# A change to a kernel

A Trainium2 kernel in Tile for eight cores. Each change is traced through the code before it is run; then its result is given, and at the end why.

## The inputs

From the reference program:

~~~python
D_MODEL = 1024
BATCH = 1
SEQ = 256
DEPTH = 2
MIX_WIDTH = 2 * D_MODEL
HEAD_DIM = 128
HGRN_WIDTH = MIX_WIDTH // 2
NSA_WIDTH = MIX_WIDTH - HGRN_WIDTH
HGRN_HEADS = HGRN_WIDTH // HEAD_DIM
NSA_HEADS = NSA_WIDTH // HEAD_DIM
NSA_KV_GROUPS = 2
NSA_HEADS_PER_GROUP = NSA_HEADS // NSA_KV_GROUPS
KV_WIDTH = NSA_KV_GROUPS * HEAD_DIM
N_BRANCHES = 3
HGRN_CHUNK = 64
CMP_BLOCK = 32
CMP_STRIDE = 16
SEL_BLOCK = 64
N_SELECT = 16
WINDOW = 512
Q_BLOCK = 128
ROPE_THETA = 500000.0
ROT_DIM = HEAD_DIM // 4
NORM_EPS = 1e-6
FORCE_SCORE = 1e4
IN_SPLITS = (HGRN_WIDTH, HGRN_WIDTH, HGRN_WIDTH, HGRN_WIDTH,
             NSA_WIDTH, KV_WIDTH, KV_WIDTH, KV_WIDTH, KV_WIDTH, KV_WIDTH, KV_WIDTH,
             NSA_HEADS * N_BRANCHES, NSA_WIDTH)
IN_COLS = sum(IN_SPLITS)
kernel_name = "hgrn2_nsa_parallel_hybrid"
_drawn_inputs = setup_float32
def setup_float32(seed: int = 0) -> dict:
    key = jax.random.key(0)
    k = jax.random.split(key, 16)
    def nrm(kk, shape, scale):
        return jax.random.normal(kk, shape, jnp.float32) * scale
    L, D = CMP_BLOCK, HEAD_DIM
    return {
        "x": nrm(k[0], (BATCH, SEQ, D_MODEL), 1.0),
        "pre_norm": 1.0 + nrm(k[1], (DEPTH, D_MODEL), 0.02),
        "post_norm": 1.0 + nrm(k[2], (DEPTH, D_MODEL), 0.02),
        "w_in": nrm(k[3], (DEPTH, D_MODEL, IN_COLS), D_MODEL ** -0.5),
        "hgrn_lb_logits": nrm(k[4], (DEPTH, HGRN_WIDTH), 0.5),
        "hgrn_out_norm": 1.0 + nrm(k[5], (DEPTH, HEAD_DIM), 0.02),
        "cmp_pos_k": nrm(k[6], (DEPTH, L, D), 0.1),
        "cmp_w1_k": nrm(k[7], (DEPTH, L * D, D), (L * D) ** -0.5),
        "cmp_b1_k": nrm(k[8], (DEPTH, D), 0.01),
        "cmp_w2_k": nrm(k[9], (DEPTH, D, D), D ** -0.5),
        "cmp_pos_v": nrm(k[10], (DEPTH, L, D), 0.1),
        "cmp_w1_v": nrm(k[11], (DEPTH, L * D, D), (L * D) ** -0.5),
        "cmp_b1_v": nrm(k[12], (DEPTH, D), 0.01),
        "cmp_w2_v": nrm(k[13], (DEPTH, D, D), D ** -0.5),
        "w_out": nrm(k[14], (DEPTH, MIX_WIDTH, D_MODEL), MIX_WIDTH ** -0.5),
    }
def setup_float32(seed=0):
    import zlib
    import numpy as np
    out = dict(_drawn_inputs(seed))
    spreads = {}
    factors = {'cmp_pos_k': 8.0, 'cmp_b1_k': 64.0, 'cmp_b1_v': 8.0}
    for name, (base, spread) in spreads.items():
        noise = np.random.default_rng([zlib.crc32(name.encode()), seed]).standard_normal(out[name].shape)
        drawn = base * np.exp(spread * noise) if base else spread * noise
        out[name] = __import__('jax').numpy.asarray(drawn.astype(out[name].dtype))
    for name, factor in factors.items():
        out[name] = (out[name] * factor).astype(out[name].dtype)
    return out
def setup_inputs():
    return {k: jnp.asarray(v).astype(jnp.bfloat16) for k, v in setup_float32(0).items()}
~~~

## The kernel

This version passes the check below. Parts that the changes do not touch are left out, as marked.

~~~python
import numpy as np
import ml_dtypes
from concourse import mybir
import concourse.bass as bass
A = mybir.AluOpType
AF = mybir.ActivationFunctionType
AX = mybir.AxisListType
BF = mybir.dt.bfloat16
F32 = mybir.dt.float32
F16 = mybir.dt.float16
GROUPS = [list(range(8))]
EPS = 1e-6
SCALE = 128 ** -0.5
EMAX = 1e18
LEVELS = [64, 32, 16, 8, 4, 2, 1]
def input_shard_spec():
    return {"hgrn_lb_logits": (None, ("core_a", "core_b", "hbm")),
            "x": (None, ("core_a", "core_b", "hbm"), None)}
def _consts():
    bf = ml_dtypes.bfloat16
    c = {}
    c["ident"] = np.eye(128, dtype=np.float32).astype(bf)
# ... lines 23 to 25 left out
    for r in range(8):
        for p in range(16):
            for q in range(8):
                f8[r * 16 + p, q, p * 8 + q] = 1
    c["fold"] = f8.astype(bf)
    g = np.zeros((128, 128), np.float32)
    idx = np.arange(128)
# ... lines 33 to 42 left out
    for r in range(8):
        if (r // 2) in (0, 2):
            kv[r, 0], kv[r, 1] = cs[:, 0], cs[:, 1]
            kv[r, 1, 0:16] *= -1
        else:
            kv[r, 0] = 1.0
    c["ropekv"] = kv
# ... lines 50 to 62 left out
    return {
        "pg": g.view(bf),
        "pa": np.concatenate([c["ident"], rp.astype(bf), np.eye(128).astype(np.float16).view(bf),
                              (s <= t).astype(np.float16).view(bf), c["cmask"].reshape(128, -1)], 1),
        "fold": c["fold"].reshape(128, -1),
        "ropekv": c["ropekv"],
        "ropeq": c["ropeq"],
    }
def kernel(tc, ins, outs):
    nc = tc.nc
    V, S, T, G = nc.vector, nc.scalar, nc.tensor, nc.gpsimd
# ... lines 74 to 76 left out
    with tc.sbuf_pool(name="cst", bufs=1) as cp, tc.sbuf_pool(name="wts", bufs=1) as wp, \
# ... lines 78 to 80 left out
        def b1(shape, dt=F32, name="b1"):
            return p1.tile(shape, dt, name=name, tag="b1")
        def load_const(name, shape, dt, eng):
            t = cp.tile(shape, dt, name="c_" + name)
            eng.dma_start(out=t[:], in_=cn[name][:])
            return t
        def gvec(ap, name, eng):
            t = cp.tile([128, 256], BF, name=name)
            eng.dma_start(out=t[:], in_=ap.rearrange("(q f) -> q f", q=4).unsqueeze(0).to_broadcast((32, 4, 256)))
            return t
        S.preload_act_table_set("natural_log_exp_and_others")
        W = [dict(), dict()]
        gpre = [None, None]
        gpost = [None, None]
        C = {}
        wshape = {"cmp": [128, 8, 128], "w1": [128, 2, 8, 128], "w2": [128, 2, 128], "wo": [128, 2, 1024]}
        for l in range(2):
            W[l]["sm"] = wp.tile([128, 262], BF, name=f"sm{l}")
            W[l]["Z"] = wp.tile([128, 2, 256], BF, name=f"Z{l}")
            for nm in ("f", "cmp", "kv", "w1", "q", "nq", "i", "hz", "nz", "w2", "wo"):
                W[l][nm] = wp.tile(wshape.get(nm, [128, 8, 128]), BF, name=f"w{nm}{l}")
        wcols = {"f": (128, 1024), "kv": (128, 5632), "q": (128, 0), "nq": (128, 4096), "i": (128, 2048),
                 "hz": (128, 3072), "nz": (128, 6680)}
        def wcol(dst, l, off, n):
            nc.sync.dma_start(out=dst, in_=w_in[l, :, bass.ds(off, n)].rearrange("(k p) c -> p k c", p=128))
        def load_w(l, names):
            w = W[l]
            g, dq = pid % 2, pid // 2
            for nm in names:
                if nm in wcols:
                    wcol(w[nm][:], l, pid * wcols[nm][0] + wcols[nm][1], 128)
                elif nm == "cmp":
                    wcol(w["cmp"][:, :, 0:32], l, g * 128 + dq * 32 + 5120, 32)
                    wcol(w["cmp"][:, :, 32:64], l, g * 128 + dq * 32 + 5376, 32)
                elif nm == "gt":
                    wcol(w["cmp"][:, :, 64:67], l, pid * 3 + 6656, 3)
                elif nm == "w1":
                    for kd, pn in enumerate(("cmp_w1_k", "cmp_w1_v")):
                        for lq in range(4):
                            src = ins[pn][l, lq * 1024:(lq + 1) * 1024, :].rearrange("(j d) h -> d j h", j=8)
                            nc.sync.dma_start(out=w["w1"][lq * 32:lq * 32 + 32, kd], in_=src[bass.ds(dq * 32, 32)])
                elif nm == "w2":
                    nc.sync.dma_start(out=w["w2"][:, 0], in_=ins["cmp_w2_k"][l])
                    nc.sync.dma_start(out=w["w2"][:, 1], in_=ins["cmp_w2_v"][l])
                else:
                    for hf in range(2):
                        nc.sync.dma_start(out=w["wo"][:, hf], in_=ins["w_out"][l, bass.ds(pid * 128 + 1024 * hf, 128), :])
        def gate_load(l, nm, src):
            t = W[l][nm]
            d = t[0:1, 0, 0, 0:1] if nm == "w1" else t[0:1, 0, 0:1]
            G.tensor_copy(d, src)
        def load_small(l, eng):
            w = W[l]
            dq = pid // 2
            sm = w["sm"]
            w["pos"] = sm[0:8, 0:256].rearrange("j (k q d) -> j k q d", k=2, q=4)
            w["b1"], w["gh"], w["lbt"] = sm[:, 256:258], sm[:, 258:259], sm[:, 259:261]
            for kd, nm in enumerate(("cmp_b1_k", "cmp_b1_v")):
                eng.dma_start(out=w["b1"][:, kd:kd + 1], in_=ins[nm][l].unsqueeze(1))
            eng.dma_start(out=w["gh"], in_=ins["hgrn_out_norm"][l].unsqueeze(1))
            for kd, nm in enumerate(("cmp_pos_k", "cmp_pos_v")):
                eng.dma_start(out=w["pos"][:, kd],
                              in_=ins[nm][l, :, bass.ds(dq * 32, 32)].rearrange("(q j) d -> j q d", q=4))
            if l == 1:
                for ll in range(2):
                    eng.dma_start(out=w["lbt"][:, ll:ll + 1], in_=ins["hgrn_lb_logits"][ll].unsqueeze(1))
        xo = sb.tile([128, 256], BF, name="xo")
        nc.sync.dma_start(out=xo[:], in_=x[0].flatten().rearrange("(p f) -> p f", p=128))
        gsum = load_const("pg", [128, 256], BF, nc.scalar)[:].bitcast(F32)
        gpre[0] = gvec(ins["pre_norm"][0], "gpre0", nc.scalar)
        pa = load_const("pa", [128, 448], BF, nc.scalar)
        pid = nc.partition_id()
        ident, rot = pa[:, 0:128], pa[0:32, 128:160]
# ... lines 154 to 156 left out
        zdum = cp.tile([128, 512], BF, name="zdum")
        V.memset(zdum[:], 0.0)
        epst = cp.tile([128, 1], F32, name="epst")
        V.memset(epst[:], EPS)
        for l in range(2):
            V.memset(W[l]["cmp"][:, :, 67:96], 0.0)
        load_w(0, ("f", "cmp"))
        load_small(0, nc.gpsimd)
        ropekv = cp.tile([128, 256], F32, name="ropekv")
        C["ones"] = cp.tile([128, 128], BF, name="ones")
        V.memset(C["ones"][:], 1.0 / 128)
        C["mseg"] = cp.tile([128, 9, 128], F16, name="mseg")
        C["amask"] = cp.tile([128, 5, 128], BF, name="amask")
        C["causal"] = cp.tile([128, 128], BF, name="causal")
        Abig = cp.tile([128, 2, 128], BF, name="Abig")
        V.memset(Abig[:], 0.0)
        def loads_b(src):
            gate_load(0, "kv", src)
            load_w(0, ("kv", "gt"))
            for cc_ in range(2):
                nc.sync.dma_start(out=ropekv[96 * cc_:96 * cc_ + 32, :],
                                  in_=cn["ropekv"][bass.ds(pid, 1), cc_].rearrange("a p t -> p (a t)"))
            load_w(0, ("w1",))
            C["ropeq"] = load_const("ropeq", [32, 512], F32, nc.sync)[:].rearrange("p (c t) -> p c t", c=2)
            load_w(0, ("q", "w2"))
            C["fold"] = load_const("fold", [128, 1024], BF, nc.sync)[:].rearrange("p (q m) -> p q m", q=8)
        def loads_c(src):
            gate_load(0, "nq", src)
            load_w(0, ("nq", "i", "nz", "hz", "wo"))
            gpost[0] = gvec(ins["post_norm"][0], "gpost0", nc.sync)
            gpre[1] = gvec(ins["pre_norm"][1], "gpre1", nc.sync)
            load_w(1, ("w2", "w1", "f"))
        def loads_d(src):
            gate_load(1, "cmp", src)
            load_w(1, ("cmp", "gt", "kv", "q", "nq"))
        def loads_e(src):
            gate_load(1, "i", src)
            load_w(1, ("i", "hz", "nz"))
        def loads_f(src):
            gate_load(1, "wo", src)
            load_w(1, ("wo",))
            gpost[1] = gvec(ins["post_norm"][1], "gpost1", nc.sync)
        after_h = [loads_b, loads_e]
        after_snd = [loads_c, loads_f]
        after_y = [loads_d, None]
        def prep_masks():
            ms = C["mseg"]
            V.tensor_scalar(ms[:, 0], upto, -1.0, 1.0, A.mult, A.add)
            for n, m in enumerate(LEVELS):
                u = upto.rearrange("p (b t) -> p b t", t=2 * m)
                V.tensor_tensor(ms[:, n + 1].rearrange("p (b t) -> p b t", t=2 * m), u,
                                u[:, :, m - 1:m].to_broadcast((128, 64 // m, 2 * m)), A.not_equal)
            V.tensor_copy(ms[:, 8], upto)
        def prep_masks2():
            V.tensor_tensor(C["causal"][:], upto, identh, A.subtract)
            V.tensor_scalar(C["causal"][:], C["causal"][:], 1e30, None, A.mult)
            am = C["amask"]
            V.memset(am[:, 0:4], 0.0)
            for n, m in enumerate((8, 4, 2, 1)):
                u = upto.rearrange("p (b t) -> p b t", t=2 * m)
                o = am[:, n].rearrange("p (b t) -> p b t", t=2 * m)
                nb = 64 // m
                V.tensor_copy(o[:, 0:1, m:2 * m], u[:, 0:1, m - 1:m].to_broadcast((128, 1, m)))
                V.tensor_tensor(o[:, 1:nb, m:2 * m], u[:, 1:nb, m - 1:m].to_broadcast((128, nb - 1, m)),
                                u[:, 0:nb - 1, 2 * m - 1:2 * m].to_broadcast((128, nb - 1, m)), A.subtract)
            V.tensor_copy(am[:, 4], ident)
        def prep_rot(l):
            w = W[l]
            eng = V if l else G
            eng.tensor_copy(w["cmp"][:, :, 96:112], w["kv"][:, :, 16:32])
            eng.tensor_copy(w["cmp"][:, :, 112:128], w["kv"][:, :, 0:16])
        def prep_pos(l):
            w = W[l]
            pt = b1([128, 2, 8], BF, name="post")
            for kd in range(2):
                T.transpose(pt[:, kd], w["sm"][0:8, 128 * kd:128 * kd + 128], ident[0:8, 0:8])
            w["zp"] = cp.tile([128, 2, 8], BF, name=f"zp{l}")
            V.tensor_copy(w["zp"][:], pt[:])
        def prep_cmp(l):
            w = W[l]
            hp0 = b1([128, 2], name="hp0")
            for kd in range(2):
                for j in range(8):
                    T.matmul(hp0[:, kd:kd + 1], lhsT=w["w1"][:, kd, j], rhs=w["zp"][:, kd, j:j + 1], start=(j == 0), stop=(j == 7))
            w["hp0"] = hp0
            if l == 0:
                prep_cb(l)
        def prep_cb(l):
            w, hp0 = W[l], W[l]["hp0"]
            w["cb"] = cp.tile([128, 2], F32, name=f"cb{l}")
            V.scalar_tensor_tensor(w["cb"][:], w["b1"], 0.25, hp0[:], A.mult, A.add)
        def prep_w2(l):
            w = W[l]
            w["w2r"] = cp.tile([128, 32], BF, name=f"w2r{l}")
            V.tensor_scalar(w["w2r"][:, 0:16], w["w2"][:, 0, 16:32], -1.0, None, A.mult)
            V.tensor_copy(w["w2r"][:, 16:32], w["w2"][:, 0, 0:16])
            w["ghf"] = cp.tile([128, 1], F32, name=f"ghf{l}")
            V.tensor_copy(w["ghf"][:], w["gh"])
        def prep_lb():
            lb = cp.tile([128, 1], F32, name="lb")
            V.tensor_tensor(lb[:], W[1]["lbt"][:, 0:1], W[1]["lbt"][:, 1:2], A.subtract)
            S.activation(lb[:], lb[:], AF.Exp)
            V.tensor_scalar(lb[:], lb[:], 1.0, None, A.add)
            W[1]["lb"] = cp.tile([128, 1], F32, name="lbi")
            V.reciprocal(W[1]["lb"][:], lb[:])
        def stat(src, name, ss, junk=None):
            junk = junk or sb.tile([128, 256], F32, name=name + "j", tag="junk", bufs=2)
            S.activation(junk[:], src, AF.Square, accum_out=ss)
        def stat_sum(ss, name, n=1):
            ms = b1([128, n], name=name + "ms")
            T.matmul(ms[:], lhsT=gsum, rhs=ss, start=True, stop=True)
            return ms
        def rstd(ms, name, bias=None, mid=None):
            ln = sb.tile([128, 1], F32, name=name + "ln", tag="ln", bufs=2)
            S.activation(ln[:], ms, AF.Ln, bias=epst[:] if bias is None else bias)
            if mid:
                mid()
            rs = sb.tile([128, 1], F32, name=name + "rs", tag="rs", bufs=3)
            S.activation(rs[:], ln[:], AF.Exp, scale=-0.5)
            return rs
        def keep_warm(n):
            dm = b1([128, 512], name="warm")
            for _ in range(n):
                T.matmul(dm[:], lhsT=zdum[:, 0:128], rhs=zdum[:], start=True, stop=True)
        def gather_h(xg, rs, l):
            h = sb.tile([128, 256], BF, name="h")
            V.tensor_scalar(h[:], xg, rs[:], None, A.mult)
            hs = sb.tile([128, 256], BF, name=f"hs{l}")
            for j, cpy in enumerate((V.tensor_copy, S.copy)):
                hp = b1([128, 128], BF, name="hp")
                T.transpose(hp[:], h[:, 128 * j:128 * j + 128], ident)
                cpy(hs[:].rearrange("p (j q c) -> p j q c", q=4, j=2)[:, j], hp[:].rearrange("p (c q) -> p q c", q=4))
            ha = sb.tile([128, 8, 256], BF, name=f"ha{l}")
# ... lines 290 to 295 left out
            after_h[l](hs[0:1, 0:1])
            keep_warm(8 if l else 9)
            prep_rot(l)
            if l == 0:
                prep_masks()
            return ha
        def proj_T(ps, wt, ha, ks=range(8), cols=slice(0, 128)):
            for n in ks:
                k = 2 * (n % 4) + n // 4
                T.matmul(ps.rearrange("p (R c) -> p R c", R=8), lhsT=wt[:, k, cols], rhs=ha[:, :, 32 * n:32 * n + 32],
                         start=(n == 0), stop=(n == 7))
        def layer(l, ha):
            w = W[l]
            Z = w["Z"]
            pf = b1([128, 256], name="pf")
            proj_T(pf[:], w["f"], ha)
            e = sb.tile([128, 256], F32, name="fe")
            nlf = sb.tile([128, 256], F16, name="nlf")
            S.activation(e[:], pf[:], AF.Exp, scale=-1.0)
            V.tensor_scalar(e[:], e[:], EMAX, None, A.min)
            pcm = b1([128, 256], name="pcm")
            pk = b1([128, 256], name="pk")
            sndf = sb.tile([128, 158], F32, name=f"snd{l}")
            snd = sndf[:].bitcast(BF)
            cz = sb.tile([64, 256], BF, name="cz")
            gts = sb.tile([128, 256], F16, name="gts")
            kr1 = sb.tile([32, 256], F32, name="kr1")
            kr2 = sb.tile([32, 256], F32, name="kr2")
            if l == 0:
                proj_T(pcm[0:64, :], w["cmp"], ha, cols=slice(0, 64))
                S.copy(cz[:], pcm[0:64, :])
                S.activation(nlf[:], e[:], AF.Ln, bias=1.0)
                proj_T(pk[:], w["kv"], ha)
                S.copy(snd[:, 0:256], pk[:])
                proj_T(pcm[64:128, :], w["cmp"], ha, cols=slice(64, 128))
            else:
                proj_T(pcm[:], w["cmp"], ha)
                V.tensor_tensor(kr1[:], pcm[96:128, :], ropekv[96:128, :], A.mult)
                sp_ = sb.tile([128, 256], F32, name="fsp")
                S.activation(sp_[:], e[:], AF.Ln, bias=1.0)
                S.activation(e[:], e[:], AF.Ln, scale=w["lb"][:], bias=1.0)
                S.copy(cz[:], pcm[0:64, :])
                V.tensor_tensor(nlf[:], sp_[:], e[:], A.subtract)
                proj_T(pk[:], w["kv"], ha)
                S.copy(snd[:, 0:256], pk[:])
                S.copy(gts[64:67, :], pcm[64:67, :])
            for kd in range(2):
                for lq in range(4):
                    (G if kd and lq > 1 else V).tensor_copy(Z[lq * 32:lq * 32 + 32, kd, 0:232], cz[kd * 32:kd * 32 + 32, 8 * lq:8 * lq + 232])
            if l == 0:
                prep_pos(0)
                V.tensor_tensor(kr2[:], pk[0:32, :], ropekv[0:32, :], A.mult)
                V.tensor_tensor(kr1[:], pcm[96:128, :], ropekv[96:128, :], A.mult)
            else:
                V.tensor_tensor(kr2[:], pk[0:32, :], ropekv[0:32, :], A.mult)
            V.tensor_tensor(snd[0:32, 0:256], kr1[:], kr2[:], A.add)
            ke = sb.tile([128, 256], F32, name="ke")
            kt = sb.tile([128, 256], BF, name="kt")
            ltp = b1([128, 2, 128], F16, name="ltp")
            nlt = sb.tile([128, 2, 128], F16, name="nlt")
            def decay_t():
                for i in range(2):
                    T.transpose(ltp[:, i], nlf[:, 128 * i:128 * i + 128], identh)
                S.copy(nlt[:], ltp[:])
            nqT = sb.tile([128, 256], BF, name="nqT")
            qt = sb.tile([128, 256], BF, name="qt")
            def proj_nq():
                pn = b1([128, 256], name="pn")
                proj_T(pn[:], w["nq"], ha)
                S.mul(nqT[:], pn[:], -SCALE)
            pq = {}
            def proj_q(half=None):
                if half != 1:
                    pq[0] = b1([128, 256], name="pq")
                proj_T(pq[0][:], w["q"], ha, ks=range(8) if half is None else range(4 * half, 4 * half + 4))
                if half != 0:
                    S.copy(qt[:], pq[0][:])
            decay_t()
            S.activation(ke[:], nlf[:], AF.Exp, scale=-1.0)
            G.tensor_scalar(kt[:], ke[:], -1.0, 1.0, A.mult, A.add)
            if l == 1:
                proj_q(0)
            Kd, Qd, Es = [], [], []
            for i in range(2):
                Es.append(sb.tile([128, 8, 128], BF, name=f"E{i}"))
                Kd.append(sb.tile([128, 8, 128], BF, name=f"Kd{i}"))
                Qd.append(sb.tile([128, 8, 128], BF, name=f"Qd{i}"))
            def decay(i, hh):
                D = b1([128, 4, 128], name="D")
                o0 = i + 4 * hh
                T.matmul(D[:], lhsT=nlt[:, i], rhs=C["mseg"][:, o0:o0 + 4], start=True, stop=True)
                S.activation(Es[i][:, 4 * hh:4 * hh + 4], D[:], AF.Exp, scale=-1.0)
            if l == 0:
                prep_cmp(0)
                for hh in range(2):
                    decay(0, hh)
                S.copy(gts[64:67, :], pcm[64:67, :])
            if l == 1:
                decay(0, 0)
            hidp = b1([128, 2, 15], name="hidp")
            for kd in range(2):
                for j in range(8):
                    T.matmul(hidp[:, kd], lhsT=w["w1"][:, kd, j],
                             rhs=Z[:, kd, 0:240].rearrange("p (n s) -> p s n", s=16)[:, j],
                             start=(j == 0), stop=(j == 7))
            V.tensor_tensor(sndf[:, 128:158].rearrange("p (a b) -> p a b", a=2), hidp[:],
                            w["cb"][:].unsqueeze(2).to_broadcast((128, 2, 15)), A.add)
            rcv = sb.tile([128, 8, 158], F32, name=f"rcv{l}")
            with tc.collective(replica_groups=GROUPS, shared_outs=[rcv[:]], sems=1) as cc:
                cc.remote_dma_broadcast_einops(rcv[:], sndf[:], remote_sem=cc.sems[0], repeat="R p f -> S p R f")
                cc.wait_inc(cc.sems[0], 16, acquire=[rcv[:]])
            if after_snd[l]:
                after_snd[l](snd[0:1, 256:257])
            if l == 0:
                prep_masks2()
            def weigh(dst, src, i, hh, r0, r1, eng):
                sl = slice(128 * i, 128 * i + 128)
                r = slice(max(4 * hh, r0), min(4 * hh + 4, r1))
                eng.tensor_tensor(dst[i][:, r], Es[i][:, r], src[:, sl].unsqueeze(1).to_broadcast((128, r.stop - r.start, 128)), A.mult)
            def wk(i, hh):
                weigh(Kd, kt, i, hh, 0, 8 - i, V)
            def wq(i, hh, eng):
                weigh(Qd, qt, i, hh, 1 - i, 8, eng)
            gate = sb.tile([128, 2, 3], F32, name="gate")
            nm = sb.tile([128, 2, 3], F32, name="nm")
            zs = sb.tile([128, 2, 3], F32, name="zs")
            G.memset(zs[:], 0.0)
            wgt = sb.tile([128, 2, 3], F32, name="wgt")
            P, sps = [None, None], [None, None]
            def scores(i):
                nk = 128 * (i + 1)
                sp = b1([128, 2, nk], name="sp")
                for b in range(2):
                    T.matmul(sp[:, b], lhsT=nqT[:, 128 * i:128 * i + 128], rhs=kvs[:, 2 * b, 0:nk], start=True, stop=False)
                    T.matmul(sp[:, b, nk - 128:nk], lhsT=ident, rhs=C["causal"], start=False, stop=True)
                sps[i] = sp
            def smax(i):
                V.tensor_reduce(nm[:, i, 0:2], sps[i][:], AX.X, A.min)
            def sexp(i):
                P[i] = sb.tile([128, 2, 128 * (i + 1)], BF, name=f"pr{i}")
                for b in range(2):
                    S.activation(P[i][:, b], sps[i][:, b], AF.Exp, bias=nm[:, i, b:b + 1], scale=-1.0, accum_out=zs[:, i, b:b + 1])
            def wgt_a(ii, cc_):
                V.scalar_tensor_tensor(wgt[:, ii, cc_], zs[:, ii, cc_], 1e-30, gate[:, ii, cc_], A.max, A.mult)
            def wgt_b(ii, cc_):
                V.reciprocal(wgt[:, ii, cc_], wgt[:, ii, cc_])
            PT, ptps = [None, None], [None, None]
            def pscale(i, eng):
                for b in range(2):
                    eng.tensor_scalar(P[i][:, b], P[i][:, b], wgt[:, i, b:b + 1], None, A.mult)
            def ptrans(i):
                ptp = b1([128, 2 * (i + 1), 128], BF, name="ptp")
                for b in range(2):
                    for kk in range(i + 1):
                        T.transpose(ptp[:, (i + 1) * b + kk], P[i][:, b, 128 * kk:128 * kk + 128], ident)
                ptps[i] = ptp
            def pt_copy(i, eng=V):
                PT[i] = sb.tile([128, 2 * (i + 1), 128], BF, name=f"PT{i}")
                (S.copy if eng is S else eng.tensor_copy)(PT[i][:], ptps[i][:])
            rq = {}
            rt = [sb.tile([32, 256], F32, name=f"rqt{n}") for n in range(2)]
            def rope_mm():
                rq[0] = b1([32, 256], name="rqr")
                T.matmul(rq[0][:], lhsT=rot, rhs=nqT[0:32, :], start=True, stop=True)
            def rope_t(n):
                V.tensor_tensor(rt[n][:], nqT[0:32, :] if n == 0 else rq[0][:], C["ropeq"][:, n], A.mult)
            def rope_add():
                V.tensor_tensor(nqT[0:32, :], rt[0][:], rt[1][:], A.add)
            gsel = pid // 4
            kvs = sb.tile([128, 4, 256], BF, name="kvs")
            u = sb.tile([128, 2, 15], F32, name="u")
            ue = sb.tile([128, 2, 15], F32, name="ue")
            hid = sb.tile([128, 2, 15], BF, name="hid")
            def unpack():
                rv = rcv[:].bitcast(BF).rearrange("p (a g) f -> p g a f", g=2)
                rv = rv[:, bass.ds(gsel, 1), :, 0:256].rearrange("p o (b k) f -> p (o b) k f", k=2)
                kvs_ = kvs[:].rearrange("p (b k) f -> p b k f", k=2)
                V.tensor_copy(kvs_[:, :, 0], rv[:, :, 0])
                G.tensor_copy(kvs_[:, :, 1], rv[:, :, 1])
            def u_sum():
                hv = rcv[:].rearrange("p (a g) f -> p g f a", g=2)
                V.tensor_reduce(u[:].rearrange("p a b -> p (a b)"),
                                hv[:, bass.ds(gsel, 1), 128:158].rearrange("p o f a -> p (o f) a"), AX.X, A.add)
                S.activation(ue[:], u[:], AF.Exp, scale=-1.0)
            if l == 0:
                for hh in range(2):
                    decay(1, hh)
            def h_a():
                V.tensor_scalar(ue[:], ue[:], 1.0, None, A.add)
            def h_b():
                V.reciprocal(ue[:], ue[:])
            def h_c():
                V.tensor_tensor(hid[:], u[:], ue[:], A.mult)
            it = sb.tile([128, 256], BF, name="it")
            pi = {}
            def proj_i(half=None):
                if half != 1:
                    pi[0] = b1([128, 256], name="pi")
                proj_T(pi[0][:], w["i"], ha, ks=range(8) if half is None else range(4 * half, 4 * half + 4))
                if half != 0:
                    S.copy(it[:], pi[0][:])
            def gates():
                gp = b1([128, 2, 4], F16, name="gp")
                for i in range(2):
                    T.transpose(gp[:, i, 0:3], gts[64:67, 128 * i:128 * i + 128], identh[64:67, 64:67])
                S.activation(gate[:, :, 0:2], gp[:, :, 1:3], AF.Exp, scale=-1.0)
                S.activation(gate[:, :, 2:3], gp[:, :, 0:1], AF.Exp, scale=-1.0)
                G.tensor_scalar(gate[:], gate[:], 1.0, None, A.add)
            TA, TB = {}, {}
            Am = [sb.tile([128, 4, 128], BF, name=f"Am{i}") for i in range(2)]
            Ad = sb.tile([128, 2, 128], BF, name="Ad")
            axs = sb.tile([128, 128], BF, name="axs")
            def tprod(dst, i, lv):
                T.matmul(dst, lhsT=Kd[i][:, lv + 1 - i], rhs=Qd[i][:, lv + 1 - i], start=True, stop=True)
            def tree_a():
                TA[0] = b1([128, 2, 2, 128], name="TA0")
                for i in range(2):
                    for lv in range(2):
                        tprod(TA[0][:, lv, i], i, lv)
                TA[1] = b1([128, 2, 128], name="TA1")
                for i in range(2):
                    tprod(TA[1][:, i], i, 2)
            def copy_a():
                S.copy(Abig[0:64, :, 64:128], TA[0][0:64, 0, :, 64:128])
                for b in range(2):
                    S.copy(Abig[64 * b:64 * b + 32, :, 64 * b + 32:64 * b + 64], TA[0][64 * b:64 * b + 32, 1, :, 64 * b + 32:64 * b + 64])
                for b in range(4):
                    S.copy(Abig[32 * b:32 * b + 16, :, 32 * b + 16:32 * b + 32], TA[1][32 * b:32 * b + 16, :, 32 * b + 16:32 * b + 32])
            def tree_b(i):
                TB[i] = b1([128, 4, 128], name="TB")
                for lv in range(4):
                    tprod(TB[i][:, lv], i, lv + 3)
            def mask_b(i):
                V.tensor_tensor(Am[i][:], TB[i][:], C["amask"][:, 0:4], A.mult)
            def tree_dx():
                TB[2] = b1([128, 3, 128], name="TD")
                for i in range(2):
                    sl = slice(128 * i, 128 * i + 128)
                    T.matmul(TB[2][:, i], lhsT=kt[:, sl], rhs=qt[:, sl], start=True, stop=True)
                T.matmul(TB[2][:, 2], lhsT=Kd[0][:, 0], rhs=Qd[1][:, 7], start=True, stop=True)
            def mask_d():
                V.tensor_tensor(Ad[:], TB[2][:, 0:2], C["amask"][:, 4:5].to_broadcast((128, 2, 128)), A.mult)
            def copy_x():
                S.copy(axs[:], TB[2][:, 2])
            oh = {}
            def hout(i):
                if i == 0:
                    oh[0] = b1([128, 256], name="oh")
                sl = slice(128 * i, 128 * i + 128)
                rh = [Abig[:, i], Ad[:, i]] + [Am[i][:, lv] for lv in range(4)]
                for n, r in enumerate(rh):
                    T.matmul(oh[0][:, sl], lhsT=itok[:, i], rhs=r, start=(n == 0), stop=(n == 5 and i == 0))
                if i == 1:
                    T.matmul(oh[0][:, sl], lhsT=itok[:, 0], rhs=axs[:], start=False, stop=True)
            kcT = sb.tile([128, 15], BF, name="kcT")
            vcm = sb.tile([15, 128], BF, name="vcm")
            pc = {}
            kr = sb.tile([32, 2, 15], F32, name="kr")
            def compress2():
                pc[0] = b1([128, 160], name="pc")
                T.matmul(pc[0][:, 0:15], lhsT=w["w2"][:, 0], rhs=hid[:, 0], start=True, stop=True)
                T.matmul(pc[0][0:32, 15:30], lhsT=w["w2r"][:], rhs=hid[:, 0], start=True, stop=True)
                T.matmul(pc[0][0:15, 32:160], lhsT=hid[:, 1], rhs=w["w2"][:, 1], start=True, stop=True)
            def kc_a():
                V.tensor_tensor(kr[:], pc[0][0:32, 0:30].rearrange("p (c n) -> p c n", c=2), C["ropeq"][:, :, 31:256:16], A.mult)
            def kc_copy():
                S.copy(kcT[32:64, :], pc[0][32:64, 0:15])
                S.copy(kcT[64:128, :], pc[0][64:128, 0:15])
            def kc_b():
                V.tensor_tensor(kcT[0:32, :], kr[:, 0], kr[:, 1], A.add)
            def vc_copy():
                S.copy(vcm[:], pc[0][0:15, 32:160])
            vt = sb.tile([128, 4, 128], BF, name="vt")
            itok = sb.tile([128, 2, 128], BF, name="itok")
            tk = {}
            def v_tok():
                tk["v"] = b1([128, 4, 128], BF, name="vtp")
                for b in range(2):
                    for kk in range(2):
                        T.transpose(tk["v"][:, 2 * b + kk], kvs[:, 2 * b + 1, 128 * kk:128 * kk + 128], ident)
            def v_copy(eng=S):
                (S.copy if eng is S else eng.tensor_copy)(vt[:], tk["v"][:])
            def i_tok():
                tk["i"] = b1([128, 2, 128], BF, name="itp")
                for i in range(2):
                    T.transpose(tk["i"][:, i], it[:, 128 * i:128 * i + 128], ident)
            def i_copy():
                V.tensor_copy(itok[:], tk["i"][:])
            pcs = sb.tile([128, 2, 16], BF, name="pcs")
            def c_scores():
                tk["c"] = b1([128, 2, 16], name="scp")
                for i in range(2):
                    T.matmul(tk["c"][:, i, 0:15], lhsT=nqT[:, 128 * i:128 * i + 128], rhs=kcT[:], start=True, stop=False)
                    T.matmul(tk["c"][:, i, 0:15], lhsT=ident, rhs=C["cmask"][:, i, 0:15], start=False, stop=True)
            def c_max():
                V.tensor_reduce(nm[:, :, 2], tk["c"][:, :, 0:15], AX.X, A.min)
            def c_max_s():
                V.tensor_scalar(nm[:, :, 2], nm[:, :, 2], 1e20, None, A.min)
            def c_exp():
                for i in (1, 0):
                    S.activation(pcs[:, i, 0:15], tk["c"][:, i, 0:15], AF.Exp, bias=nm[:, i, 2:3], scale=-1.0, accum_out=zs[:, i, 2:3])
            def c_scale():
                for i in range(2):
                    V.tensor_scalar(pcs[:, i, 0:15], pcs[:, i, 0:15], wgt[:, i, 2:3], None, A.mult)
            both = slice(0, 2)
            pctp, PcT = {}, sb.tile([15, 2, 128], BF, name="PcT")
            def c_trans():
                pctp[0] = b1([15, 2, 128], BF, name="pctp")
                for i in range(2):
                    T.transpose(pctp[0][:, i], pcs[:, i, 0:15], ident)
            def pct_copy():
                V.tensor_copy(PcT[:], pctp[0][:])
            zg = sb.tile([128, 2, 256], BF, name="zg")
            ze = sb.tile([128, 2, 256], F32, name="ze")
            pz = {}
            pz[0] = p2.tile([128, 2, 256], F32, name="pz", tag="pz")
            def proj_z(a):
                proj_T(pz[0][:, a], w[("hz", "nz")[a]], ha)
            def z_exp(a):
                S.activation(ze[:, a], pz[0][:, a], AF.Exp, scale=-1.0)
            def z_min(a, eng=V):
                eng.tensor_scalar(ze[:, a], ze[:, a], EMAX, None, A.min)
            def z_sig(a):
                S.activation(ze[:, a], ze[:, a], AF.Ln, bias=1.0)
                S.activation(ze[:, a], ze[:, a], AF.Exp, scale=-1.0)
            def z_mul(a):
                V.tensor_tensor(zg[:, a], ze[:, a], pz[0][:, a], A.mult)
            sq = sb.tile([128, 256], BF, name="sq")
            rst = sb.tile([128, 256], F32, name="rst")
            def o_sq():
                S.activation(sq[:], oh[0][:], AF.Square)
            ssp = {}
            def o_ss():
                ssp[0] = b1([128, 256], name="ssp")
                T.matmul(ssp[0][:], lhsT=C["ones"], rhs=sq[:], start=True, stop=True)
            def o_rms():
                S.activation(rst[:], ssp[0][:], AF.Ln, bias=epst[:])
                S.activation(rst[:], rst[:], AF.Exp, scale=-0.5)
            on = {}
            def pv(i):
                if i == 1:
                    on[0] = b1([128, 256], name="on")
                sl = slice(128 * i, 128 * i + 128)
                for b in range(2):
                    for kk in range(i + 1):
                        T.matmul(on[0][:, sl], lhsT=vt[:, 2 * b + kk], rhs=PT[i][:, (i + 1) * b + kk], start=(b + kk == 0), stop=False)
                T.matmul(on[0][:, sl], lhsT=vcm[:], rhs=PcT[:, i], start=False, stop=True)
            if l == 1:
                decay(0, 1)
                proj_q(1)
                decay(1, 0)
                decay(1, 1)
                proj_nq()
                wk(0, 0)
                wk(0, 1)
                wq(0, 0, V)
                wq(0, 1, G)
                wk(1, 0)
                wq(1, 0, V)
                proj_i(0)
                rope_mm()
                rope_t(0)
# ... lines 658 to 660 left out
                u_sum()
                wk(1, 1)
                wq(1, 1, G)
                gates()
                tree_a()
                copy_a()
                proj_i(1)
                scores(1)
                scores(0)
# ... lines 670 to 674 left out
                smax(0)
                tree_b(0)
                tree_dx()
                tree_b(1)
                proj_z(1)
                mask_b(0)
                mask_d()
                compress2()
                z_exp(1)
                z_min(1, G)
                kc_copy()
                kc_a()
                wgt_a(1, both)
                kc_b()
                sexp(0)
                wgt_b(1, both)
                vc_copy()
                i_tok()
                pscale(1, V)
                proj_z(0)
                wgt_a(0, both)
                wgt_b(0, both)
                z_sig(1)
                z_exp(0)
                pscale(0, V)
                c_scores()
                v_tok()
                ptrans(1)
                ptrans(0)
                c_max()
                i_copy()
                c_max_s()
                c_exp()
                mask_b(1)
                copy_x()
                v_copy()
                wgt_a(both, 2)
                z_min(0)
                wgt_b(both, 2)
                c_scale()
                pt_copy(1)
                pt_copy(0)
            else:
                proj_nq()
                proj_q(0)
                rope_mm()
                proj_q(1)
                wk(0, 0)
                wk(0, 1)
                rope_t(0)
                rope_t(1)
                wk(1, 0)
                rope_add()
                wq(0, 1, G)
                unpack()
                u_sum()
                wq(0, 0, V)
                wq(1, 0, V)
                wq(1, 1, G)
                gates()
                scores(1)
                scores(0)
                smax(1)
                sexp(1)
                h_a()
                h_b()
                smax(0)
                prep_w2(0)
                h_c()
                wk(1, 1)
                tree_a()
                tree_b(0)
                G.tensor_copy(W[1]["sm"][0:1, 0:256], kvs[0:1, 1])
                G.tensor_copy(W[1]["sm"][0:1, 256:261], kvs[0:1, 1, 0:5])
                load_small(1, nc.gpsimd)
                sexp(0)
                copy_a()
                mask_b(0)
                proj_i()
                tree_dx()
                tree_b(1)
                compress2()
                v_tok()
                proj_z(1)
                wgt_a(1, both)
                kc_a()
                kc_copy()
                wgt_b(1, both)
                kc_b()
                v_copy()
                pscale(1, V)
                i_tok()
                vc_copy()
                c_scores()
                z_exp(1)
                wgt_a(0, both)
                wgt_b(0, both)
                mask_b(1)
                c_max()
                c_max_s()
                pscale(0, V)
                c_exp()
                mask_d()
                copy_x()
                ptrans(1)
                pt_copy(1, S)
                ptrans(0)
                i_copy()
                proj_z(0)
                z_min(1)
                wgt_a(both, 2)
                z_sig(1)
                wgt_b(both, 2)
                c_scale()
                c_trans()
                hout(0)
                hout(1)
                z_exp(0)
                pt_copy(0)
                pct_copy()
                z_mul(1)
                z_min(0)
                o_sq()
                z_sig(0)
            if l == 1:
                hout(0)
                hout(1)
                o_sq()
                c_trans()
                z_sig(0)
                pct_copy()
                z_mul(1)
            mix = [sb.tile([128, 256], BF, name=f"mix{a}") for a in range(2)]
            if l == 0:
                pv(1)
                pv(0)
                V.tensor_tensor(mix[1][:], on[0][:], zg[:, 1], A.mult)
                o_ss()
                o_rms()
                z_mul(0)
            else:
                o_ss()
                pv(1)
# ... lines 818 to 821 left out
            ohz = sb.tile([128, 256], F32, name="ohz")
# ... lines 823 to 825 left out
            ys = sb.tile([128, 2, 1024], BF, name=f"ys{l}")
            mixv = [m[:].rearrange("p (t i) -> p i t", i=2) for m in mix]
            yps = [b1([128, 512], name="yp") for _ in range(4)]
            for kd in (1, 0):
                for j in range(4):
                    T.matmul(yps[j][:], lhsT=mixv[kd][:, j // 2],
                                    rhs=w["wo"][:, kd, 512 * (j % 2):512 * (j % 2) + 512], start=(kd == 1), stop=(kd == 0))
            for j, cpy in enumerate((S.copy, V.tensor_copy, S.copy, V.tensor_copy)):
                cpy(ys[:, j // 2, 512 * (j % 2):512 * (j % 2) + 512], yps[j][:])
            yr = sb.tile([128, 2, 1024], BF, name=f"yr{l}")
# ... lines 836 to 843 left out
            if l == 0:
                prep_pos(1)
                keep_warm(3)
            else:
                keep_warm(4)
            yo = b1([128, 256], name="yo")
            for q in range(8):
                T.matmul(yo[:], lhsT=C["fold"][:, q], rhs=yr[:, q // 4, 256 * (q % 4):256 * (q % 4) + 256], start=(q == 0), stop=(q == 7))
            return yo
        xg0 = sb.tile([128, 256], F32, name="xg0")
        V.tensor_tensor(xg0[:], xo[:], gpre[0][:], A.mult)
        sx = sb.tile([128, 1], F32, name="sx")
# ... lines 856 to 860 left out
        sxn, sxe = sb.tile([128, 1], F32, name="sxn"), sb.tile([128, 1], F32, name="sxe")
# ... lines 862 to 864 left out
        xg1 = sb.tile([128, 256], F32, name="xg1")
        G.tensor_tensor(xg1[:], xo[:], gpre[1][:], A.mult)
        st = sb.tile([128, 3], F32, name="st")
        yg = sb.tile([128, 256], F32, name="yg", tag="yg")
        yg2 = sb.tile([128, 256], F32, name="yg2")
# ... lines 870 to 872 left out
        keep_warm(3)
        prep_cmp(1)
        G.tensor_tensor(yg2[:], yg[:], gpre[1][:], A.mult)
        dj = sb.tile([128, 256], F32, name="dj")
# ... lines 877 to 880 left out
        mqs = sb.tile([128, 2], F32, name="mqs")
# ... lines 882 to 885 left out
        ha = gather_h(xg1[:], rstd(mqs[:, 1:2], "s1", sxe[:]), 1)
        prep_cb(1)
        prep_w2(1)
        prep_lb()
        xc = sb.tile([128, 256], F32, name="xn0")
        V.scalar_tensor_tensor(xc[:], yg[:], rs[:], xo[:], A.mult, A.add)
        yo = layer(1, ha)
        yg = sb.tile([128, 256], F32, name="yg", tag="yg")
        sy = sb.tile([128, 1], F32, name="sy")
# ... lines 895 to 897 left out
        xn = sb.tile([128, 256], BF, name="xn1")
        V.scalar_tensor_tensor(xn[:], yg[:], rs[:], xc[:], A.mult, A.add)
        xc = xn
        xa = sb.tile([128, 8, 256], BF, name="xa")
# ... lines 902 to 908 left out
        for n, sl in enumerate(parts):
            (nc.sync, nc.scalar)[n % 2].dma_start(out=ov[sl], in_=xa[sl])
~~~

## The check

Each version is built for the chip and then run in the instruction-level simulator with its race detector on. The run must end, and the outputs must be finite and agree with the reference within bounds. A version can fail by a data race, a semaphore race, a deadlock, NaN or inf, wrong values, a read of memory that it has not written, or a refusal by the build. The simulator fills memory that was never written with NaN and refuses most reads of bytes that still belong to an earlier tile. Tile gives a tile its slot at its first write; tiles of one tag take their slots in the order in which the code first writes them, while other ready work may be reordered; a deadlock over slots is found when the kernel is built.

## Change 1, to the kernel above

~~~diff
--- before.py
+++ after.py
@@ -179,10 +179,10 @@
             load_w(0, ("w1",))
             C["ropeq"] = load_const("ropeq", [32, 512], F32, nc.sync)[:].rearrange("p (c t) -> p c t", c=2)
             load_w(0, ("q", "w2"))
-            C["fold"] = load_const("fold", [128, 1024], BF, nc.sync)[:].rearrange("p (q m) -> p q m", q=8)
         def loads_c(src):
             gate_load(0, "nq", src)
             load_w(0, ("nq", "i", "nz", "hz", "wo"))
+            C["fold"] = load_const("fold", [128, 1024], BF, nc.sync)[:].rearrange("p (q m) -> p q m", q=8)
             gpost[0] = gvec(ins["post_norm"][0], "gpost0", nc.sync)
             gpre[1] = gvec(ins["pre_norm"][1], "gpre1", nc.sync)
             load_w(1, ("w2", "w1", "f"))
@@ -232,15 +232,14 @@
                 T.transpose(pt[:, kd], w["sm"][0:8, 128 * kd:128 * kd + 128], ident[0:8, 0:8])
             w["zp"] = cp.tile([128, 2, 8], BF, name=f"zp{l}")
             V.tensor_copy(w["zp"][:], pt[:])
-        def prep_cmp(l):
+        def prep_cmp(l, kds=range(2)):
             w = W[l]
-            hp0 = b1([128, 2], name="hp0")
-            for kd in range(2):
+            if 0 in kds:
+                w["hp0"] = b1([128, 2], name="hp0")
+            hp0 = w["hp0"]
+            for kd in kds:
                 for j in range(8):
                     T.matmul(hp0[:, kd:kd + 1], lhsT=w["w1"][:, kd, j], rhs=w["zp"][:, kd, j:j + 1], start=(j == 0), stop=(j == 7))
-            w["hp0"] = hp0
-            if l == 0:
-                prep_cb(l)
         def prep_cb(l):
             w, hp0 = W[l], W[l]["hp0"]
             w["cb"] = cp.tile([128, 2], F32, name=f"cb{l}")
@@ -343,6 +342,7 @@
                 for lq in range(4):
                     (G if kd and lq > 1 else V).tensor_copy(Z[lq * 32:lq * 32 + 32, kd, 0:232], cz[kd * 32:kd * 32 + 32, 8 * lq:8 * lq + 232])
             if l == 0:
+                prep_masks2()
                 prep_pos(0)
                 V.tensor_tensor(kr2[:], pk[0:32, :], ropekv[0:32, :], A.mult)
                 V.tensor_tensor(kr1[:], pcm[96:128, :], ropekv[96:128, :], A.mult)
@@ -386,14 +386,17 @@
                 T.matmul(D[:], lhsT=nlt[:, i], rhs=C["mseg"][:, o0:o0 + 4], start=True, stop=True)
                 S.activation(Es[i][:, 4 * hh:4 * hh + 4], D[:], AF.Exp, scale=-1.0)
             if l == 0:
-                prep_cmp(0)
-                for hh in range(2):
-                    decay(0, hh)
-                S.copy(gts[64:67, :], pcm[64:67, :])
-            if l == 1:
+                decay(0, 0)
+            else:
                 decay(0, 0)
             hidp = b1([128, 2, 15], name="hidp")
             for kd in range(2):
+                if l == 0:
+                    prep_cmp(0, (kd,))
+                    if kd == 1:
+                        decay(0, 1)
+                        S.copy(gts[64:67, :], pcm[64:67, :])
+                        prep_cb(0)
                 for j in range(8):
                     T.matmul(hidp[:, kd], lhsT=w["w1"][:, kd, j],
                              rhs=Z[:, kd, 0:240].rearrange("p (n s) -> p s n", s=16)[:, j],
@@ -406,8 +409,6 @@
                 cc.wait_inc(cc.sems[0], 16, acquire=[rcv[:]])
             if after_snd[l]:
                 after_snd[l](snd[0:1, 256:257])
-            if l == 0:
-                prep_masks2()
             def weigh(dst, src, i, hh, r0, r1, eng):
                 sl = slice(128 * i, 128 * i + 128)
                 r = slice(max(4 * hh, r0), min(4 * hh + 4, r1))
@@ -715,10 +716,8 @@
                 pt_copy(1)
                 pt_copy(0)
             else:
-                proj_nq()
-                proj_q(0)
+                proj_q()
                 rope_mm()
-                proj_q(1)
                 wk(0, 0)
                 wk(0, 1)
                 rope_t(0)
@@ -740,6 +739,7 @@
                 h_b()
                 smax(0)
                 prep_w2(0)
+                proj_nq()
                 h_c()
                 wk(1, 1)
                 tree_a()
~~~

### Trace

1. The hunks, in order.
- Hunk 1/2: the `C["fold"]` load moves from `loads_b` to `loads_c`, after "wo" of layer 0. Touches SBUF tile `c_fold` [128,1024] BF and the sync DMA queue.
- Hunk 3: `prep_cmp` takes `kds`; `hp0` is made when 0 is in `kds`; the call of `prep_cb` leaves it. Touches PSUM tile `hp0`, tag b1.
- Hunk 4: `prep_masks2()` is called before `prep_pos(0)`; a later hunk removes the old call. Touches `C["causal"]`, `C["amask"]`.
- Hunk 5: in layer 0 `decay(0, 0)` comes first, then inside the hidp loop come `prep_cmp(0,(kd,))` and, at kd=1, `decay(0, 1)`, the gts copy and `prep_cb(0)`. Touches b1 tiles `hp0`, `hidp`, `D`.
- Hunk 6: removal of the old `prep_masks2()`.
- Hunk 7: in layer 0's order `proj_nq()` goes from the front, and `proj_q()` replaces the two halves.
- Hunk 8: `proj_nq()` is put after `prep_w2(0)`. Touches `nqT` and PSUM tile `pn`.

2. `C["fold"]`: is the name bound before its reader? `loads_c` runs through `after_snd[0]`, which layer 0 calls after the collective block. The reader is `T.matmul(yo[:], lhsT=C["fold"][:, q], ...)` at the end of `layer`, later in the code than that call. The tile comes from the `cp` pool with its own name, and the DMA is its only writer. Its matmul waits through Tile's dependency on the DMA. The gate of `loads_c`, `gate_load(0, "nq", src)`, orders only the load of `nq` behind its G write. Closed.

3. `prep_cmp`: does `W[l]["hp0"]` exist on each call? Layer 0, kd=0: `0 in (0,)` is true, so the tile is made and column 0 gets 8 matmuls, j=0 with start, j=7 with stop. kd=1: `0 in (1,)` is false, `hp0 = w["hp0"]` finds the tile, and column 1 gets its 8. The bare `prep_cmp(1)` in the main body has `range(2)`, contains 0, and runs as before. `prep_cb(1)` is called explicitly in the main body; `prep_cb(0)` is now inside the kd==1 arm, after both columns. Each start clears the bits of hp0's bank, per the Trainium skill's PSUM page, but column 0 is finished by then and its data stay. Closed.

4. `w["zp"]` before `prep_cmp(0,(0,))`: `prep_pos(0)` writes it earlier, in the `if l == 0` block after the Z copies. `w["cb"]` is read by the `V.tensor_tensor(sndf[:, 128:158]...)` after the loop, and `prep_cb(0)` writes it inside the loop. Closed.

5. Do interleaved groups spoil each other? Order on the tensor engine: D(0,0), hp0 column 0, hidp kd=0, hp0 column 1, D(0,1), hidp kd=1. hp0 and hidp are separate PSUM tiles, each padded to a bank, and no group stays open over another in the same bank. hidp kd=1's start clears the bits of hidp's bank after kd=0's group is finished. No harm.

6. Can the b1 slots lock up? First writes in order: pf, pcm, pk, post, ltp, D, hp0, hidp, D. Holders at the second D: pcm until the gts copy, hp0 until `prep_cb(0)`, hidp until its add into sndf. The gts copy needs only pcm, and pf, post, ltp and the first D have finite readers before it. pk is read by `S.copy(snd...)` and the kr2 product, neither waiting for D. The first readers do not depend on later b1 tiles, so four live tiles are the requirement: pcm, hp0, hidp, D. The bufs count of p1 is left out, but the tail of `layer` allocates four `yp` tiles whose matmuls all run kd=1 before any finishes, so four fit. Closed.

7. `prep_masks2` earlier: it reads `upto`, `identh` and `ident`, which come from `pa`, and writes `causal` and `amask`, allocated in the main body before `loads_b` is defined. `prep_masks` already read `upto` earlier in `gather_h`. The readers (`scores`, `mask_b`, `mask_d`) are later. Closed.

8. `proj_q()` with `half=None`: `half != 1` allocates `pq`, `ks=range(8)` gives n=0 start and n=7 stop, and `half != 0` copies to `qt`. All readers of `qt` (`wq`, `tree_dx`) follow. Closed.

9. Now `proj_nq`. Which line writes `nqT` first in layer 0? The writers are `S.mul(nqT[:], pn[:], -SCALE)` in `proj_nq` and `V.tensor_tensor(nqT[0:32, :], rt[0][:], rt[1][:], A.add)` in `rope_add`. The tile is made in this call of `layer` by `nqT = sb.tile([128, 256], BF, name="nqT")`.
The printed layer-0 order is now: `proj_q()`, `rope_mm()`, wk(0,0), wk(0,1), `rope_t(0)`, `rope_t(1)`, wk(1,0), `rope_add()`, ..., `gates()`, `scores(1)`, `scores(0)`, `smax(1)`, `sexp(1)`, ..., `smax(0)`, `prep_w2(0)`, `proj_nq()`.
Does anything before that list write `nqT`? The body above calls, among others, `decay_t`, `decay`, `proj_q(0)` (l==1), and the preps, and no line of it writes `nqT`; `proj_nq` is only defined there. Nothing does.

10. Follow the readers. `rope_mm` does `T.matmul(rq[0][:], lhsT=rot, rhs=nqT[0:32, :], start=True, stop=True)`: 32 partitions by 256 of `nqT`, with no writer before it. The tile has not even received a slot, since that comes with its first write. `rope_t(0)` multiplies the same bytes by ropeq. `rope_add` then is the first write, to partitions 0..31 only, from values derived from those reads. `scores(1)` takes `lhsT=nqT[:, 128:256]` over 128 partitions, of which 32..127 have no writer at all; `scores(0)` the same with columns 0..127.

11. Could reordering save it? Could Tile put `proj_nq` ahead of `rope_mm` as ready work? Tile derives dependencies from the order in the code: a write traced after a read is a write-after-read, so `S.mul` must wait for the reads in `rope_mm`, `rope_t` and `scores`, not the reverse. The order is fixed, and fixed wrongly.

12. Could the bytes hold something from an earlier tile of that tag? Layer 0 is the first call of `layer`, so no earlier `nqT` exists; the bytes are unwritten NaN, or another tile's. In layer 1, `proj_nq()` stands before `rope_mm()`, which is sound there.

13. Later consequences, briefly: `proj_nq` would then overwrite `nqT[:]` with the unrotated projection, so `c_scores` would use queries without rotation even if the reads were legal. That is a second fault behind the first.

14. Ranking. Steps 2 to 8 leave no fault. Step 10 is certain on every schedule: `rope_mm` in layer 0 reads `nqT` before any write to it. It comes before any output could be compared, and before NaN would spread through `scores`. The forecast is a refused read of memory that was never written; NaN on the way or a complaint at build over a tile without a slot are the lesser alternatives.

Verdict before the run: it reads memory that it has not written, or goes out of bounds (chance of passing: 2 in 100).

### Result

The version read memory that it had not written, or went out of bounds.

~~~text
concourse.bass_interp.WorkerFailure: Worker process crashed during simulation: 1 (exit code 1), 2 (exit code 1), 3 (exit code 1), 4 (exit code 1), 5 (exit code 1), 6 (exit code 1), 7 (exit code 1), 8 (exit code 1)
Worker 1 raised RuntimeError: Attempt to read data for sbuf tensor nqT_332 (id: 66) accessed memory that's uninitialized
(The other workers' errors are in this exception's `raised`, and on stderr.)
~~~

## Trying a fix

Steps 9 and 10 found this fault: worker 1's "sbuf tensor nqT_332 (id: 66)" is layer 0's `nqT`, read by `rope_mm()` before `proj_nq()` writes it. The projection must precede its first reader; putting it directly after `proj_q()` keeps the new, unsplit q projection in front.

~~~diff
--- before.py
+++ after.py
@@ -718,4 +718,5 @@
             else:
                 proj_q()
+                proj_nq()
                 rope_mm()
                 wk(0, 0)
@@ -740,5 +741,4 @@
                 smax(0)
                 prep_w2(0)
-                proj_nq()
                 h_c()
                 wk(1, 1)
~~~

All 128 partitions of `nqT` are now written before `rope_mm`, and `rope_add` rotates rows 0 to 31 before `scores` and `c_scores`, so the refused read and the lost rotation both go. The b1 order becomes pq, pn, rqr; pq and pn each have a ScalarE reader needing no later tile. The remaining risk is a slot deadlock or an ordering fault in the moved preparations that the first error hid; it looks small. Chance of passing: 92 in 100.

The patched version passed the check.

The run confirms the order: with `proj_nq()` ahead of `rope_mm()` the refused read is gone, and no deadlock or wrong value shows behind it; the patched version was not run on a chip. The patch cures the fault. It gives up only the late place of `proj_nq()`; the undivided `proj_q()` stays first. The other moves passed together and were not tested alone. Layer 1 needs no mending, since its `proj_nq()` already precedes `rope_mm()`.

## Why change 1 failed

The rule is the check's: a matmul's read of memory never written fails. A write placed later in the code cannot move ahead of that read, because Tile makes the write wait for it. In the kernel before the change, `proj_nq()` stood first in layer 0's branch and protected these reads.

A chip would be harmed (not run): `scores` would use arbitrary bytes, and the late `proj_nq` would leave unrotated queries for `c_scores`. The code settles that.

The trace in hindsight. The forecast before the first run was right. Steps 9 and 10 decided it.

Step 1 numbers its items "Hunk 1/2" to "Hunk 8"; the diff has seven hunks, and the fold move takes one of them. Step 2's "orders only the load of `nq`" is too narrow: a DMA's wait sits on the issuing sequencer, by the Trainium skill's DMA page, so sync DMAs issued behind it are held too.

Steps 6 and 7 rest on left-out lines, likely ones for the `p1` count and the definitions of `upto` and `identh`; the patched version's pass agrees with both. The first result settles step 12's doubt: the bytes were uninitialized. Step 13's second fault is real in the code, and the patched version lacks it, because `rope_add` again comes after `proj_nq`.

To carry over. When a change moves the call of a helper that writes a tile, list every writer and every reader of that tile and check that the writes standing before each reader still cover all the bytes that it reads, in each branch separately.
